# A change to a kernel

A Trainium2 kernel in Tile. Each change is traced through the code before it is run; then its result is given, and at the end why.

## The inputs

From the reference program:

~~~python
D_MODEL = 1024
BATCH = 1
SEQ = 256
DEPTH = 2
N_MIXERS = 2
ROPE_THETA = 500000.0
ROT_DIM = 16
Q_BLOCK = 128
NORM_EPS = 1e-6
NEG_INF = -1e30
DA_HEAD_DIM = 64
DA_V_DIM = 2 * DA_HEAD_DIM
DA_HEADS = D_MODEL // DA_V_DIM
NSA_HEAD_DIM = 64
NSA_HEADS = D_MODEL // NSA_HEAD_DIM
NSA_KV_GROUPS = 2
NSA_HEADS_PER_GROUP = NSA_HEADS // NSA_KV_GROUPS
NSA_CMP_BLOCK = 32
NSA_CMP_STRIDE = 16
NSA_CMP_HIDDEN = 4 * NSA_HEAD_DIM
NSA_SEL_BLOCK = 64
NSA_TOP_N = 16
NSA_WINDOW = 512
NSA_FORCE = 1e4
NSA_IN_DIM = NSA_HEADS * NSA_HEAD_DIM + 6 * NSA_KV_GROUPS * NSA_HEAD_DIM + 3 * NSA_HEADS
MOE_GROUPS = 4
MOE_EXPERTS_PER_GROUP = 8
MOE_EXPERTS = MOE_GROUPS * MOE_EXPERTS_PER_GROUP
MOE_TOP_K = 2
MOE_HIDDEN = D_MODEL // 4
HEAD_DIM = 64
D_MIX = D_MODEL
GROUP_W = D_MIX // 4
N_HEADS_A = GROUP_W // HEAD_DIM
N_HEADS_B = GROUP_W // HEAD_DIM
N_GROUPS_C = 4
N_GROUPS_D = 4
MOBA_BLOCK = 256
MOBA_TOPK = 3
QBLOCK = 128
ROPE_DIM = HEAD_DIM // 4
SGU_CHUNK = 128
D_FF = 2816
def setup_inputs(seed=0):
    out = dict(first_inputs(seed))
    for name, value in second_inputs(seed + 1).items():
        if name != "x":
            out[name + "_2"] = value
    return out
def setup_inputs(seed=0):
    import zlib
    import numpy as np
    out = dict(_drawn_inputs(seed))
    spreads = {}
    factors = {'diff_lambda': 7.032,
     'diff_subln_g': 4.088,
     'nsa_cmp_pos': 27.484,
     'nsa_cmp_b1': 31.457,
     'moe_b_group': 22.791,
     'moe_b_expert': 22.981,
     'b_forget_2': 64.0,
     'sgu_ln_g_2': 8.0,
     'sgu_ln_b_2': 31.315,
     'sgu_b_2': 3.593,
     'conv_b_2': 6.704,
     'pool_scale_2': 3.676}
    for name, (base, spread) in spreads.items():
        noise = np.random.default_rng([zlib.crc32(name.encode()), seed]).standard_normal(out[name].shape)
        drawn = base * np.exp(spread * noise) if base else spread * noise
        out[name] = __import__('jax').numpy.asarray(drawn.astype(out[name].dtype))
    for name, factor in factors.items():
        out[name] = (out[name] * factor).astype(out[name].dtype)
    return out
~~~

## The kernel

This version passes the check below. Parts that the changes do not touch are left out, as marked.

~~~python
import math
from contextlib import ExitStack
import numpy as np
import concourse.bass as bass
import concourse.tile as tile
from concourse import mybir
F32 = mybir.dt.float32
F32R = mybir.dt.float32r
BF16 = mybir.dt.bfloat16
I32 = mybir.dt.int32
U32 = mybir.dt.uint32
AF = mybir.ActivationFunctionType
OP = mybir.AluOpType
AX = mybir.AxisListType
PSUM = bass.MemoryType.PSUM
S = 256
D = 1024
KT = D // 128
# ... lines 19 to 23 left out
DFF = 2816
NE = 32
MAGIC = 12582912.0
RING, T1, T2 = 7, 9, 6
NSPLIT = 2
# ... lines 29 to 37 stand in the diff
                  ("ada_b1", 48), ("nsa_cmp_pos", 32), ("ln1_g_2", 16), ("ln1_b_2", 16), ("ln2_g_2", 16), (None, 256),
                  ("conv_b_2", 88), ("ln2_b_2", 16), ("final_g", 8), ("diff_subln_g", 1), ("nsa_cmp_b1", 4),
                  ("sgu_b_2", 8), (None, 384),
                  ("conv_w_2", 264), ("pool_scale_2", 4)):
    if _name is None:
# ... lines 43 to 47 left out
NS = 4
ND = NE - NS
# ... lines 50 to 54 left out
def _quad(rs, s=0):
    return [(32 * i, 32, r, s) for i, r in enumerate(rs)]
STATIC = [_pair(ND, ND + 1), _pair(ND + 2, ND + 3)]
PASSES = [_quad(range(8, 12)), _quad(range(12, 16)), _quad(range(24, 28)), _heavy(0), _pair(5, 6),
          _quad(range(16, 20)), _pair(3, 4), _heavy(1), _quad(range(20, 24)), [(0, 64, 2, 0), (64, 32, 2, 64), (96, 32, 7, 0)]]
REST = [[_heavy(0, 128), _heavy(1, 128), [(0, 64, 2, 96), (64, 32, 2, 160)]],
        [_pair(3, 4, 64), [(0, 32, 5, 64), (32, 32, 6, 64), (64, 32, 7, 32), (96, 32, 8, 32)],
         _quad(range(9, 13), 32), _quad(range(13, 15), 32)],
        [x for e in range(ND, NE) for x in (_heavy(e, 64), [(0, 64, e, 192)])]]
REST_RANKS = [(0, 3), (3, 15), (ND, NE)]
def shape_constants():
    p = np.arange(128)
    cf = np.zeros((128, C_END), np.float32)
    cf[:, C_ID:C_ID + 128] = np.eye(128)
    cf[:, C_NEG:C_NEG + 128] = np.where(p[None, :] > p[:, None], np.float32(NEG), 0)
    cf[:, C_UINC:C_UINC + 128] = p[:, None] <= p[None, :]
    inv_freq = (np.float32(500000.0) ** (-np.arange(0, 16, 2, dtype=np.float32) / np.float32(16))).astype(np.float32)
    pos = np.arange(S, dtype=np.float32)
    ang = pos[:, None] * inv_freq[None, :]
    cos, sin = np.cos(ang).astype(np.float32), np.sin(ang).astype(np.float32)
# ... lines 75 to 81 stand in the diff
    cf[:, C_KR:C_KR + 32] = np.where(e < NS, -16384 * (1 + e), 31 - e)
    cf[:, C_KC:C_KC + 64] = np.where(q % 32 < NS, -16384 * (1 + q % 32), 31 - q % 32)
    cf[:, C_EC] = p % 32
    cf[:, C_CAP:C_CAP + 32] = CAP
    cf[:, C_M8:C_M8 + 8] = p[:, None] % 8 == np.arange(8)[None, :]
    cf[:, C_G8:C_G8 + 240] = np.arange(240)[None, :] == 112 + p[:, None] // 8
    tq = p[:, None] + np.arange(2)[None, :] * 128
    n = np.arange(16)
    ok = (16 * n[None, None, :] + 31 <= tq[:, :, None]) & (n < 15)
    cf[:, C_CMPN:C_CMPN + 32] = np.where(ok, 0, np.float32(NEG)).reshape(128, 32)
    cf[:, C_CMPM:C_CMPM + 32] = ok.reshape(128, 32)
    cf[:, C_BLK:C_BLK + 8] = (p[:, None] // 16) == np.arange(8)[None, :]
    cf[:, C_LSEL:C_LSEL + 4] = (p[:, None] < 8) & (p[:, None] % 4 == np.arange(4)[None, :])
    t = np.arange(S)
    band = np.zeros((S, 4, S), np.float32)
    for g, win in enumerate(POOL_WINDOWS):
        cnt = np.minimum(t + 1, win).astype(np.float32)
        d = t[None, :] - t[:, None]
        band[:, g] = np.where((d >= 0) & (d < win), 1 / cnt[None, :], 0) - (d == 0)
    b = np.zeros((128, 4, 384), np.float32)
    b[:, :, :256] = band[:128]
    b[:, :, 256:] = band[128:, :, 128:]
    return {"const_f": cf, "const_band": b.reshape(128, 1536)}
def emit(tc, A, out, dbg=None):
# ... lines 106 to 108 left out
    with ctx:
        cons = ctx.enter_context(tc.tile_pool(name="cons", bufs=1))
        wp = ctx.enter_context(tc.tile_pool(name="wp", bufs=RING))
        sp = ctx.enter_context(tc.tile_pool(name="sp", bufs=2))
        hp = ctx.enter_context(tc.tile_pool(name="hp", bufs=8))
        tp = ctx.enter_context(tc.tile_pool(name="tp", bufs=2))
        ps = ctx.enter_context(tc.tile_pool(name="ps", bufs=4, space=PSUM))
        def con(shape, name, dt=F32):
            return cons.tile(shape, dt, name=name, tag=name)
        def heap(shape, name, dt=F32):
            return hp.tile(shape, dt, name=name, tag="heap")
        def tmp(shape, name, dt=F32, bufs=None):
            n = int(np.prod(shape[1:])) * (2 if dt == BF16 else 4)
            if n > 1024:
                assert n <= 2048, (name, n)
                return tp.tile(shape, dt, name=name, tag="t2k", bufs=T2)
            if n > 384:
                return tp.tile(shape, dt, name=name, tag="t1k", bufs=T1)
            return tp.tile(shape, dt, name=name, tag=name, bufs=bufs or 2)
        def bank(shape, name, tag="ps", dt=F32):
            return ps.tile(shape, dt, name=name, tag=tag, bufs=4)
# ... lines 130 to 132 left out
        mm = nc.tensor.matmul
        def copy(o, i, eng=0):
            if eng == 0:
                act(o, i, AF.Copy)
            else:
                dve.tensor_copy(o, i)
        vec = heap([128, N_VEC, 128], "vec")
        pool.memset(vec[:, 0, :], 0.0)
        pool.memset(vec[:, 1:, :], 0.0)
        cf = con([128, C_END], "cf")
        nc.sync.dma_start(cf, A["const_f"])
        xn = heap([128, 2, D], "xn")
        pi = con([128, 2], "posi", I32)
        lam = tmp([128, 4, 64], "lam")
        def vload(name, src, eng=nc.sync):
            r0 = VEC_ROWS[name]
            n = src.shape[0]
            while n:
                t, r = divmod(r0, 128)
                m = min(n, 128 - r)
                eng.dma_start(vec[r:r + m, t, :], src[src.shape[0] - n:src.shape[0] - n + m, :])
# ... lines 154 to 173 left out
        ident = cf[:, C_ID:C_ID + 128]
        identb = con([128, 128], "identb", BF16)
# ... lines 176 to 179 left out
        ustrb = con([128, 128], "ustrb", BF16)
        dve.tensor_sub(ustrb, uinc, ident)
        onesb = con([128, 128], "onesb", BF16)
        dve.memset(onesb, 1.0)
        ones = con([128, 1], "ones")
# ... lines 185 to 205 left out
        for k2 in range(KT // 2):
# ... lines 207 to 212 left out
        def wload(src, shape, name="w"):
# ... lines 214 to 225 left out
        def split(w, shape, n=NSPLIT, eng=(dve,) * 8):
# ... lines 227 to 247 left out
        def proj_nat(hh, hl, W, groups, evac, fill=None, fine=0):
            for c0, n in groups:
                for half in range(2):
                    w = wload(kp(W[512 * half:512 * half + 512, c0:c0 + n]), [128, 4, n])
                    fresh = fine > 0
                    wh, wl = first_split(w, [128, 4, n], fine == 1) if fresh else split(w, [128, 4, n])
                    fine -= 1
                    if half == 0:
                        pt = [bank([128, n], "pn", "acc") for _ in range(2)]
# ... lines 257 to 270 left out
        def proj_T(hh, hl, chunk, evac, take, korder=tuple(range(KT))):
            for j in range(4):
# ... lines 273 to 275 left out
                ps_ = [p[:, 0, :], p[:, 1, :] if j < 3 else bank([128, S], "pT", "acc")]
# ... lines 277 to 300 left out
        def ada(i, v):
            box = []
            def step(c):
# ... lines 304 to 314 left out
                row = tmp([128, 256], "adarow")
# ... lines 316 to 324 left out
        def preload(func, after):
            d = tmp([128, 1], "preload")
            act(d, after, func, scale=0.0, bias=ones)
        def moments(n, place, both=True):
            sums, seen = {}, []
            def add(eng, name, x):
# ... lines 331 to 365 left out
        def rsqrt(x, scale, eps, name="rt"):
            shape = list(x.shape)
# ... lines 368 to 385 left out
        def rows(*cols):
# ... lines 387 to 391 left out
        def affine(o, x, scale, bias, on_dve):
            if on_dve:
                dve.tensor_scalar(o, x, scale, bias, op0=OP.mult, op1=OP.add)
            else:
                act(o, x, AF.Identity, scale=scale, bias=bias)
# ... lines 397 to 430 left out
        def rope_tables():
# ... lines 432 to 441 left out
            c3 = math.floor((2 * math.pi - c1 - c2) * 2 ** 27) / 2 ** 27
# ... lines 443 to 459 left out
        def scores(qT, kz, tag):
            s1 = bank([128, 2, 256], "s1", tag)
            mm(s1, qT[:, 128:256], kz, start=True, stop=False, skip_group_check=True)
            s0 = bank([128, 2, 128], "s0", tag)
# ... lines 464 to 507 left out
        def diff_lambda():
# ... lines 509 to 512 left out
            le = tmp([128, 2], "lame")
# ... lines 514 to 517 left out
        def diff_attention(hh, hl, lamf, gate, fill, before_out):
# ... lines 519 to 540 left out
            def head_scores(h):
                s0, s1 = scores(qT[:, h, :], kz[h // 4][:, h % 4, :, :], "acc")
# ... lines 543 to 566 left out
            prev = None
            for h in range(8):
                cur = head_scores(h)
                if prev is not None:
                    head_out(h - 1, prev)
                prev = cur
# ... lines 573 to 593 left out
        def nsa_attention(hh, hl, gate, fill, before_out):
# ... lines 595 to 597 left out
            KZ = heap([128, 2, 2, S], "nkz")
            tc.keep_in_program_order(pool.memset(KZ, 0.0))
            XK = heap([128, 2, 1024], "ncx")
            X = XK[:, 0].rearrange("p (j m c) -> p j m c", j=2, m=16)
# ... lines 602 to 629 left out
            for j in range(2):
# ... lines 631 to 635 left out
                for g in range(2):
                    for half in range(2):
                        rows = slice(64 * half, 64 * half + 64)
# ... lines 639 to 693 left out
            gv = gt.rearrange("p b g h c -> p b (g h c)")
# ... lines 695 to 703 left out
            for b in range(2):
# ... lines 705 to 709 left out
                dve.tensor_add(sc, p.rearrange("p h g n -> p g h n"),
                               cf[:, None, None, C_CMPN + 16 * b:C_CMPN + 16 * b + 16].to_broadcast(bc))
                mx = tmp([128, 2, 8], "cmx")
                dve.tensor_reduce(mx, sc, axis=AX.X, op=OP.max)
                dve.tensor_sub(sc, sc, mx[:, :, :, None].to_broadcast(bc))
                act(sc, sc, AF.Exp)
                dve.tensor_mul(sc, sc, cf[:, None, None, C_CMPM + 16 * b:C_CMPM + 16 * b + 16].to_broadcast(bc))
                sm = tmp([128, 2, 8], "csm")
                dve.tensor_reduce(sm, sc, axis=AX.X, op=OP.add)
                dve.tensor_scalar(sm, sm, 1e-30, None, op0=OP.max)
                dve.reciprocal(sm, sm)
                dve.tensor_mul(sm, sm, gt[:, b, :, :, 0])
                dve.tensor_mul(sc, sc, sm[:, :, :, None].to_broadcast(bc))
                p2 = bank([128, 2, 128], "pct")
                for g in range(2):
                    nc.tensor.transpose(p2[:, g, :], sc[:, g].rearrange("p h n -> p (h n)"), ident)
                dve.tensor_copy(PcT[:, :, b * 128:(b + 1) * 128], p2)
            oh, ol = hilo(None, [128, 8, S], "no")
            def head_scores(h, g):
                s0, s1 = scores(qT[:, h, :], KZ[:, g], "acc")
                mask(s0, s1)
                p0, p1, r = softmax(s0, s1)
# ... lines 732 to 734 left out
            def pair_out(h, pp):
# ... lines 736 to 752 left out
                act(oh[:, h, :], po, AF.Copy)
                dve.tensor_sub(ol[:, h, :], po, oh[:, h, :])
            for h in range(8):
                pp = [head_scores(h, g) for g in range(2)]
                if h == 7:
                    preload(AF.Sqrt, pp[1][1][:, 1, 0:1])
# ... lines 759 to 769 left out
        def router_loads(i):
            wr[i] = con([128, KT, LG], "wr")
            br_[i] = con([128, LG], "br")
            pool.memset(wr[i], 0.0)
            pool.memset(br_[i], -3e38)
# ... lines 775 to 779 left out
            nc.sync.dma_start(br_[i][:, 8:LG], bass.AP(tensor=be.tensor, offset=be.offset, ap=[[0, 128], [1, 32]]))
        def top8(x, name):
            v = tmp([128, 2, 8], name + "v", bufs=1)
            j = tmp([128, 2, 8], name + "i", U32, bufs=1)
            for b in range(2):
# ... lines 785 to 793 stand in the diff
        def eload(w, name, i, e, eng, **kw):
            kt = 2 if name == "down" else KT
            w = w.rearrange("p (k f) -> p k f", k=kt)
            eng.dma_start(w, A["moe_w_" + name][i, e].rearrange("e (p k) f -> p (e k) f", k=kt), **kw)
            return w
        def static_loads(i):
            ring = slots("w", RING) + slots("heap", 3)
            keys = [(nm, e) for P in STATIC for nm in ("gate", "up") for _, _, e, _ in P]
            keys += [("down", e) for P in STATIC for _, _, e, _ in P]
            return ring, {(nm, r): eload(w, nm, i, slice(r - ND, r - ND + 1), nc.sync)
                          for w, (nm, r) in zip(ring, keys)}
        def router(i):
# ... lines 806 to 808 left out
            for c, v in ((0, a), (1, sh)):
                dve.tensor_mul(B8[:, :, c, :], v[:, :, None].to_broadcast([128, KT, 8]),
                               cf[:, None, C_M8:C_M8 + 8].to_broadcast([128, KT, 8]))
            pa = bank([128, 2, 8], "pa2")
            for k in range(KT):
                mm(pa, cf[:, C_G8 + 112 - 16 * k:C_G8 + 240 - 16 * k], B8[:, k], start=(k == 0), stop=(k == KT - 1))
            as2 = tmp([128, 2, 8], "as2", bufs=1)
            dve.tensor_copy(as2, pa)
            wra = tmp([128, KT, LG], "wra")
            dve.tensor_mul(wra, wr[i], a[:, :, None].to_broadcast([128, KT, LG]))
            pb = bank([128, LG], "plb")
            for k in range(KT):
                mm(pb, sh[:, k:k + 1].to_broadcast([128, 128]), wr[i][:, k, :], start=(k == 0), stop=(k == KT - 1))
            lgb = tmp([128, LG], "lgb", bufs=1)
            dve.tensor_add(lgb, pb, br_[i])
            box = []
            squares = moments(1, lambda: [(box[0][:, :, LG], False)])
            def take(k):
                if not box:
                    box.append(bank([128, 2, LG + 1], "plg"))
                pl = box[0]
                for b in range(2):
                    mm(pl[:, b, 0:LG], XT[:, k, 128 * b:128 * b + 128], wra[:, k, :], start=(k == 0 and b == 0),
                       stop=(k == KT - 1), skip_group_check=True)
                squares(k)
            return as2, lgb, box, take
        def moe(i, gate, prepared):
            as2, lgb, (pl,), _ = prepared
            ring, statics = static_loads(i)
            rt = rstd(pl[:, :, LG], EPS)
            lg = tmp([128, 2, LG], "lg", bufs=1)
            for b in range(2):
                dve.scalar_tensor_tensor(lg[:, b, :], pl[:, b, 0:LG], rt[:, b:b + 1], lgb, op0=OP.mult, op1=OP.add)
            hn = [heap([128, 2, D], f"hn{s}", F32R) for s in "hl"]
            xs = heap([128, 2, D], "xs")
            for b in range(2):
                for c in range(2):
                    p = bank([128, 512], "phn")
                    for q in range(4):
                        nc.tensor.transpose(p[:, q * 128:(q + 1) * 128], XT[:, 4 * c + q, b * 128:(b + 1) * 128], ident)
                    pv = p.rearrange("t (p k) -> t k p", k=KT)
                    hv, lv, xv = (x[:, b, :].rearrange("t (k p) -> t k p", k=KT)[:, :, 64 * c:64 * c + 64]
                                  for x in (*hn, xs))
# ... lines 852 to 876 stand in the diff
            mm(pq[:, 0:32], onesb[0:1, 0:64], keyb[:, 0:32], start=False, stop=True, skip_group_check=True)
            for b in range(2):
                mm(pq[:, 32:33], memb[:, b].rearrange("p c e -> p (c e)"), b32[:, 0:1], start=False, stop=False,
                   skip_group_check=True)
            mm(pq[:, 32:33], keyb[:, 32:96], onesb[0:1, 0:1], start=False, stop=True, skip_group_check=True)
            for b in range(2):
                mm(pq[:, 33:34], memb[:, b].rearrange("p c e -> p (c e)"), onesb[:, 0:1], start=False, stop=(b == 1),
# ... lines 884 to 889 left out
            dve.tensor_reduce(erank, krow, axis=AX.X, op=OP.add)
            Q2 = tmp([64, 64], "Q2", bufs=1)
            dve.tensor_scalar(Q2, cf[0:64, C_IB:C_IB + 64], erank, None, op0=OP.is_equal)
            pid = bank([1, 2, 32], "pid")
            mm(pid[:, 0, :], cf[0:64, C_EC:C_EC + 1], Q2[:, 0:32], start=True, stop=True, skip_group_check=True)
            mm(pid[:, 1, :], kcol[:, 1:2], Q2[:, 0:32], start=False, stop=True, skip_group_check=True)
            ids = tmp([1, 2, 32], "ids", I32, bufs=1)
            dve.tensor_copy(ids, pid)
            short = tmp([1, 32], "short", bufs=1)
            dve.tensor_sub(short, pid[:, 1, :], cf[0:1, C_CAP:C_CAP + 32])
            over = tmp([1, 4], "over", bufs=1)
            for c, (lo, hi) in enumerate([(0, NE)] + REST_RANKS):
                dve.tensor_reduce(over[:, c:c + 1], short[:, lo:hi], axis=AX.X, op=OP.max)
# ... lines 903 to 1011 stand in the diff
                return nc.values_load(ids[0:1, c, r:r + 1], engines=[engine], min_val=0, max_val=(NE - 1, S)[c],
                                      skip_runtime_bounds_check_because="a place in a permutation of the experts, or a"
                                      " number of tokens")
            slot = [0]
            ring_order = []
            def load(nm, r):
                if (nm, r) in statics:
                    return statics[nm, r]
                if slot[0] == 0:
                    new = slots("whi", 2) + slots("wlo", 2)
# ... lines 1022 to 1026 left out
                slot[0] += 1
                SP = mybir.EngineType.SP
                if r >= ND:
                    return eload(w, nm, i, slice(r - ND, r - ND + 1), nc.sync)
                kw = {"cond": reg(1, r, SP) > 0} if r >= COND else {}
                return eload(w, nm, i, bass.ds(reg(0, r, SP), 1), nc.sync, **kw)
# ... lines 1033 to 1046 stand in the diff
                    dve.memset(p, 0.0)
                w = [{r: load(nm, r) for r in experts(blocks)} for nm in ("gate", "up")]
                tiles = [id(x.tensor) for y in w for x in y.values()]
                assert len(set(tiles)) == len(tiles)
                for g in range(2):
                    for k in range(KT):
# ... lines 1053 to 1058 stand in the diff
                yl = tmp([128, 512], "yl", F32R)
                act(yh, p, AF.Copy)
                dve.tensor_sub(yl, p, yh)
                for mq in range(4):
                    m = 4 * dh + mq
                    c = slice(128 * mq, 128 * mq + 128)
                    mm(acc[m // 2][:, m % 2, :], yl[:, c], PT, start=(not started[0] and m % 2 == 0), stop=False,
                       skip_group_check=True)
                    mm(acc[m // 2][:, m % 2, :], yh[:, c], PT, start=False, stop=last, skip_group_check=True)
                started[0] = started[0] or dh == 1
            def hidden_T(a):
                pa = bank([128, 2, 128], "paT")
                for f in range(2):
                    nc.tensor.transpose(pa[:, f, :], a[:, f, :], ident)
# ... lines 1073 to 1075 left out
            def down(P, last):
                blocks, a, PT = P
                if last:
                    preload(AF.Sqrt, a[:, 0, 0:1])
                wd = {r: load("down", r) for r in experts(blocks)}
                aT = hidden_T(a)
                for dh in range(2):
                    p = bank([128, 512], "py")
                    if covered(blocks) < 128:
                        dve.memset(p, 0.0)
                    for f in range(2):
                        for row, M, r, s0 in blocks:
                            mm(p[row:row + M, :], aT[:, f, row:row + M], wd[r][:, f, 512 * dh:512 * dh + 512],
                               start=(f == 0), stop=(f == 1), skip_group_check=True)
                    scatter(p, dh, PT, last)
                    if last:
                        for m in range(4 * dh, 4 * dh + 4):
                            ev(m, acc[m // 2][:, m % 2, :])
# ... lines 1094 to 1100 stand in the diff
                    return eload(rest_w[0], nm, i, e, pool)
                p = bank([128, 2, 256], "pgu")
                if covered(blocks) < 128:
                    dve.memset(p, 0.0)
                for g, nm in enumerate(("gate", "up")):
                    for e in experts(blocks):
                        w = rload(nm, e)
                        for row, M, r, s0 in blocks:
                            for k in range(KT if r == e else 0):
                                mm(p[row:row + M, g, :], hg[:, k, row:row + M], w[:, k, :],
                                   start=(g == 0 and k == 0), stop=(k == KT - 1), skip_group_check=True)
                _, a, PT = glu(P, p)
                aT = hidden_T(a)
                py = [bank([128, 512], "py") for _ in range(2)]
                if covered(blocks) < 128:
                    for p in py:
                        dve.memset(p, 0.0)
                for e in experts(blocks):
                    w = rload("down", e)
                    for row, M, r, s0 in blocks:
                        for dh in range(2 if r == e else 0):
                            for f in range(2):
                                mm(py[dh][row:row + M, :], aT[:, f, row:row + M], w[:, f, 512 * dh:512 * dh + 512],
                                   start=(f == 0), stop=(f == 1), skip_group_check=True)
                for dh in range(2):
                    scatter(py[dh], dh, PT, False)
# ... lines 1127 to 1156 stand in the diff
            return rstd(p, EPS)
        def dump(name):
            if name in dbg:
                nc.sync.dma_start(dbg[name], XT)
        def ln_scale(p):
# ... lines 1162 to 1167 left out
            dve.scalar_tensor_tensor(mu, mu, -1.0, rt, op0=OP.mult, op1=OP.mult)
            return rt, mu
        def layer_norm(p, g, b):
            rt, mu = ln_scale(p)
            r, r1 = rows(rt), rows(mu)
            hh, hl = hilo(None, [128, KT, S], "f")
            for k in range(KT):
# ... lines 1175 to 1178 left out
                affine(x, x, g[:, k:k + 1], b[:, k:k + 1], k % 2)
                pool.tensor_sub(hl[:, k, :], x, hh[:, k, :])
            return hh, hl
        def last_norm():
            p, moment = ln_moments()
            on = heap([128, 2, D], "on")
            gb = heap([128, 2, D], "gb")
            for i, nm in enumerate(("ln2_g_2", "ln2_b_2")):
                bcast(gb[:, i, :], A[nm][DEPTH - 1], D)
            def take(k):
                moment(k)
                t = bank([128, 2, 128], "pon")
                for b in range(2):
                    nc.tensor.transpose(t[:, b, :], XT[:, k, b * 128:(b + 1) * 128], ident)
                copy(on[:, :, 128 * k:128 * k + 128], t, 0)
            def finish():
                rt, mu = ln_scale(p)
                for i in range(4):
                    b, c = i // 2, slice(512 * (i % 2), 512 * (i % 2) + 512)
                    x = on[:, b, c]
                    affine(x, x, rt[:, b:b + 1], mu[:, b:b + 1], False)
# ... lines 1200 to 1203 left out
        def add_scaled(m, p):
            dve.scalar_tensor_tensor(XT[:, m, :], XT[:, m, :], ALPHA, p, op0=OP.mult, op1=OP.add)
# ... lines 1206 to 1208 left out
        def second_small(l):
            bfc, lng, lnb = con([128, 4], "bfc"), con([128, 256], "lng"), con([128, 256], "lnb")
            swT, pwz = con([128, 4, 128], "swT"), con([128, 2, 128], "pwz")
# ... lines 1212 to 1221 left out
            def finish():
                p = bank([128, 4, 128], "psw")
                for g in range(4):
                    nc.tensor.transpose(p[:, g, :], sw[:, g, :], ident)
                dve.tensor_mul(swT, p, uinc[:, None, :].to_broadcast([128, 4, 128]))
            return finish
        def mixer(l, hh, hl, rt=None):
            W = A["w_in_2"][l]
            bfc, lng, lnb, swT, pwz = second[l]
            qk2 = heap([128, 2, 2, 512], "mqk")
            qk, qkb = qk2[:, 0], qk2[:, 1]
            vq = heap([128, 2048], "mvq")
# ... lines 1234 to 1300 left out
            def gating():
                gu = gz[:, :, 0:256]
                v = gz[:, :, 256:512].rearrange("p b (g c) -> p b g c", c=64)
                b4 = [128, 2, 4, 64]
# ... lines 1305 to 1327 left out
                pt = bank([128, 2, S], "ptr")
# ... lines 1329 to 1353 left out
            def pair_scores(j):
                s0, s1 = scores(qT[:, j, :], kz[:, j, :, :], "ps")
# ... lines 1356 to 1382 left out
            prev = pair_scores(0)
# ... lines 1384 to 1389 left out
            for j in range(1, 4):
                cur = pair_scores(j)
                pair_out(j - 1, prev)
                prev = cur
# ... lines 1394 to 1400 left out
        def ffn(l, hh, hl):
# ... lines 1402 to 1412 left out
            def up(j):
                W = []
                for side in range(2):
                    c0 = DFF * side + 256 * j
                    w = wload(kp(Wu[:, c0:c0 + 256]), [128, KT, 256])
                    W.append((first_split(w, [128, KT, 256], side == 1) if j == 0 else split(w, [128, KT, 256])) + (bank([128, 2, S], "pup"),))
                sides = [(k, side) for side in range(2) for k in range(KT)]
                for parts, order in ([(0, 1), sorted(sides)], [(2,), sides]) if j == 0 else ([(0, 1, 2), sides],):
                    for k, side in order:
                        wh, wl, p = W[side]
                        for m in range(2):
                            c = slice(m * 128, m * 128 + 128)
                            mm3(p[:, m, :], wh[:, k, c], wl[:, k, c], hh[:, k, :], hl[:, k, :], k == 0 and m == 0,
                                k == KT - 1, parts)
                u = [[conv(W[side][2][:, m, :], (DFF * side) // 128 + 2 * j + m, f"cv{side}{m}") for m in range(2)]
                     for side in range(2)]
                ah = tmp([128, 2, S], "fah", F32R)
                al = tmp([128, 2, S], "fal", F32R)
                for m in range(2):
                    act(u[0][m], u[0][m], AF.Silu)
                    dve.tensor_mul(u[0][m], u[0][m], u[1][m])
                    act(ah[:, m, :], u[0][m], AF.Copy)
                    dve.tensor_sub(al[:, m, :], u[0][m], ah[:, m, :])
                if j == NJ - 1:
                    preload(AF.Sqrt, al[:, 1, 0:1])
                return ah, al
            def down(j, P, take=None):
                ah, al = P
                w = wload(kp(Wd[256 * j:256 * j + 256, :]), [128, 2, D])
                wh, wl = split(w, [128, 2, D], eng=(pool, dve) if take else (dve, dve))
                ms = (0, 2, 4, 6, 1, 3, 5, 7)
                order = [(f, m) for m in ms for f in range(2)] if take else [(f, m) for f in range(2) for m in range(KT)]
                for f, m in order:
                    c = slice(128 * m, 128 * m + 128)
                    mm3(acc[m // 2][:, m % 2, :], wh[:, f, c], wl[:, f, c], ah[:, f, :], al[:, f, :],
                        j == 0 and f == 0 and m % 2 == 0, bool(take) and f == 1)
                    if take and f == 1:
                        add_scaled(m, acc[m // 2][:, m % 2, :])
                        if m:
                            take(ms[ms.index(m) - 1])
            prev = None
            for j in range(NJ):
                cur = up(j)
                if prev is not None:
                    down(j - 1, prev)
                prev = cur
# ... lines 1459 to 1521 left out
        for k2 in range(KT // 2):
# ... lines 1523 to 1554 left out
~~~

## The check

Each version is built for the chip and then run in the instruction-level simulator with its race detector on. The run must end, and the outputs must be finite and agree with the reference within bounds. A version can fail by a data race, a semaphore race, a deadlock, NaN or inf, wrong values, a read of memory that it has not written, or a refusal by the build. The simulator fills memory that was never written with NaN and refuses most reads of bytes that still belong to an earlier tile. Tile gives a tile its slot at its first write; tiles of one tag take their slots in the order in which the code first writes them, while other ready work may be reordered; a deadlock over slots is found when the kernel is built. The race detector takes semaphore waits and drains, with what follows from them, as order. Queue order serves between TensorE's matmuls and transposes, except in the row-tile case below; on another engine it does not order a compute instruction's write after an earlier compute instruction's read, whatever the distance. It also counts as data races, when nothing orders them, two engines on one PSUM bank and 32-partition quadrant, reads included; two matmuls from different row tiles of one tiling mode into one bank and quadrant; and two Pool instructions in which different Q7 cores both read or both write the same 16 partitions, the cores being counted from each operand's start partition. A wait on an engine's compute instruction covers its earlier compute instructions. Most reads of SBUF or PSUM bytes last written under another tensor's name are refused, padding included.

## Change 1, to the kernel above

~~~diff
--- before.py
+++ after.py
@@ -29,9 +29,10 @@
 LG = 40
 TAIL = 9
 COND = 16
+IFAT = 1
 POOL_WINDOWS = (2, 4, 8, 16)
 C_ID, C_NEG, C_UINC, C_CS, C_INVF, C_IOTA, C_CMPN, C_CMPM, C_BLK, C_LSEL, C_IB, C_KR, C_KC, C_EC, C_CAP, C_M8, C_G8, C_END = \
-    np.cumsum([0, 128, 128, 128, 64, 8, 256, 32, 32, 8, 4, 64, 32, 64, 1, 32, 8, 240]).tolist()
+    np.cumsum([0, 128, 128, 128, 64, 8, 257, 32, 32, 8, 4, 64, 32, 64, 1, 32, 8, 240]).tolist()
 VEC_ROWS = {}
 _row = 0
 for _name, _n in (("c", 8), ("ada_b0", 48), ("norm_g", 32), (None, 128),
@@ -75,7 +76,7 @@
     cs = np.stack([np.concatenate([cos, cos], 1), np.concatenate([-sin, sin], 1)], 1)
     cf[:, C_CS:C_CS + 64] = cs.reshape(2, 128, 32).transpose(1, 0, 2).reshape(128, 64)
     cf[:, C_INVF:C_INVF + 8] = inv_freq
-    cf[:, C_IOTA:C_IOTA + 256] = np.arange(256)
+    cf[:, C_IOTA:C_IOTA + 257] = np.arange(257)
     q = np.arange(64)
     cf[:, C_IB:C_IB + 64] = np.where(p[:, None] // 32 == q[None, :] // 32, q[None, :] % 32, -1)
     e = np.arange(32)
@@ -785,9 +786,7 @@
                 dve.max(v[:, b, :], x[:, b, :])
             for b in range(2):
                 dve.max_index(j[:, b, :], v[:, b, :], x[:, b, :])
-            f = tmp([128, 2, 8], name + "f", bufs=1)
-            dve.tensor_copy(f, j)
-            return v, f
+            return v, j
         def slots(tag, n):
             return [{"w": wp, "whi": sp, "wlo": sp, "heap": hp}[tag].tile([128, 2048], F32, name="ew", tag=tag)
                     for _ in range(n)]
@@ -852,25 +851,28 @@
                     act(xv, pv, AF.Copy, scale=rt[:, b:b + 1])
                     act(hv, xv, AF.Copy)
                     pool.tensor_sub(lv, xv, hv)
-            iota = cf[:, C_IOTA:C_IOTA + 256]
-            gv, gf = top8(lg[:, :, 0:8], "tg")
+            iota = cf[:, C_IOTA:C_IOTA + 257]
+            gv, gi = top8(lg[:, :, 0:8], "tg")
             other = tmp([128, 2, 4], "other", bufs=1)
-            for b in range(2):
-                dve.tensor_scalar(other[:, b, :], iota[:, 0:4], gf[:, b, 0:1], -3e38, op0=OP.not_equal, op1=OP.mult)
+            dve.tensor_tensor(other, iota[:, None, 0:4].to_broadcast([128, 2, 4]), gi[:, :, 0:1].to_broadcast([128, 2, 4]),
+                              op=OP.not_equal)
             le = tmp([128, 2, 32], "le", bufs=1)
             b4 = [128, 2, 4, 8]
-            dve.tensor_add(le.rearrange("p b (g e) -> p b g e", e=8),
-                           lg[:, :, 8:LG].rearrange("p b (g e) -> p b g e", e=8),
-                           other[:, :, :, None].to_broadcast(b4))
-            ev_, ef = top8(le, "te")
-            o1 = tmp([128, 2, 32], "o1", bufs=1)
-            memb = tmp([128, 2, 2, 32], "memb", BF16, bufs=1)
-            for b in range(2):
-                dve.tensor_scalar(o1[:, b, :], iota[:, 0:32], ef[:, b, 0:1], None, op0=OP.is_equal)
-            for c in range(2):
-                for b in range(2):
-                    dve.scalar_tensor_tensor(memb[:, b, c, :], iota[:, 0:32], ef[:, b, 1:2], o1[:, b, :],
-                                             op0=OP.is_equal, op1=OP.add)
+            dve.scalar_tensor_tensor(le.rearrange("p b (g e) -> p b g e", e=8), other[:, :, :, None].to_broadcast(b4), -3e38,
+                                     lg[:, :, 8:LG].rearrange("p b (g e) -> p b g e", e=8), op0=OP.mult, op1=OP.add)
+            ev_, ei = top8(le, "te")
+            b4 = [128, 2, 2, 32]
+            o12 = tmp(b4, "o12", bufs=1)
+            dve.tensor_tensor(o12, iota[:, None, None, 0:32].to_broadcast(b4), ei[:, :, 0:2, None].to_broadcast(b4),
+                              op=OP.is_equal)
+            memb = tmp(b4, "memb", BF16, bufs=1)
+            dve.tensor_add(memb, o12[:, :, 0:1, :].to_broadcast(b4), o12[:, :, 1:2, :].to_broadcast(b4))
+            pr = bank([128, 2, 32], "prank")
+            mm(pr[:, 0, :], ustrb, memb[:, 0, 0, :], start=True, stop=True, skip_group_check=True)
+            mm(pr[:, 1, :], onesb, memb[:, 0, 0, :], start=False, stop=False, skip_group_check=True)
+            mm(pr[:, 1, :], ustrb, memb[:, 1, 0, :], start=False, stop=True, skip_group_check=True)
+            rc = tmp(b4, "rc", bufs=1)
+            dve.scalar_tensor_tensor(rc[:, :, 0, :], pr, 1.0, memb[:, :, 0, :], op0=OP.add, op1=OP.mult)
             pq = bank([64, 40], "pcnt")
             for b in range(2):
                 mm(pq[:, 0:32], b32, memb[:, b, 0, :], start=(b == 0), stop=False, skip_group_check=True)
@@ -903,109 +905,114 @@
             overi = tmp([1, 4], "overi", I32, bufs=1)
             dve.tensor_scalar(over, over, 0.0, None, op0=OP.max)
             dve.tensor_copy(overi, over)
-            pr = bank([128, 2, 32], "prank")
-            mm(pr[:, 0, :], ustrb, memb[:, 0, 0, :], start=True, stop=True, skip_group_check=True)
-            mm(pr[:, 1, :], onesb, memb[:, 0, 0, :], start=False, stop=False, skip_group_check=True)
-            mm(pr[:, 1, :], ustrb, memb[:, 1, 0, :], start=False, stop=True, skip_group_check=True)
-            rc = tmp([128, 2, 2, 32], "rc", bufs=1)
-            dve.scalar_tensor_tensor(rc[:, :, 0, :], pr, 1.0, memb[:, :, 0, :], op0=OP.add, op1=OP.mult)
-            dve.tensor_scalar(rc[:, :, 0, :], rc[:, :, 0, :], -1.0, None, op0=OP.add)
             def covered(blocks):
                 return max(row + M for row, M, _, _ in blocks)
-            def one_hot(passes, Pb=None):
-                n = 128 * len(passes)
-                if Pb is None:
-                    Pb = tmp([128, 2, 256], "Pb", BF16)
+            rk = []
+            def one_hot(passes):
+                Pr = tmp([128, 2, 256], "Pr", F32R)
+                Pb = tmp([128, 2, 256], "Pb", BF16)
                 for i, blocks in enumerate(passes):
                     if covered(blocks) < 128:
-                        dve.memset(Pb[:, :, 128 * i + covered(blocks):128 * i + 128], 0.0)
-                    for row, M, r, s0 in blocks:
-                        for b in range(2):
-                            place = rk[:, b, r:r + 1] if Pb is not Pbs else rc[:, b, 0, r - ND:r - ND + 1]
-                            dve.tensor_scalar(Pb[:, b, 128 * i + row:128 * i + row + M], iota[:, s0:s0 + M], place, None,
-                                              op0=OP.is_equal)
-                Pr = tmp([128, 2, 256], "Pr", F32R)
-                act(Pr[:, :, 0:n], Pb[:, :, 0:n], AF.Copy)
+                        dve.memset(Pr[:, :, 128 * i + covered(blocks):128 * i + 128].bitcast(F32), 0.0)
+                    j = 0
+                    while j < len(blocks):
+                        row, M, r, s0 = blocks[j]
+                        n = 1
+                        while j + n < len(blocks) and blocks[j + n][1:] == (M, r + n, s0):
+                            n += 1
+                        place = rk[0][:, :, r:r + n] if rk else rc[:, :, 0, r - ND:r - ND + n]
+                        shape = [128, 2, n, M]
+                        dve.tensor_tensor(Pr[:, :, 128 * i + row:128 * i + row + n * M].rearrange("p b (r m) -> p b r m", m=M),
+                                          iota[:, None, None, 1 + s0:1 + s0 + M].to_broadcast(shape),
+                                          place[:, :, :, None].to_broadcast(shape), op=OP.is_equal)
+                        j += n
+                n = slice(0, 128 * len(passes))
+                act(Pb[:, :, n], Pr[:, :, n], AF.Copy)
                 return passes, Pb, Pr
-            def gather(hot, hg=None):
+            def gather(hot, hg=None, fresh=False):
                 passes, Pb, Pr = hot
                 n = 128 * len(passes)
-                if hg is None:
-                    hg = heap([128, KT, 256], "hg")
+                hg = hg or heap([128, KT, 256], "hg")
+                def place(p, k, part):
+                    for b in range(2):
+                        mm(p[:, k % 2, 0:n], hn[part][:, b, k * 128:(k + 1) * 128], Pr[:, b, 0:n],
+                           start=(b == 0 and part == 0 and k % 2 == 0), stop=(b == 1 and part == 1), skip_group_check=True)
+                ps_ = {}
+                for k2 in range(KT // 2 if fresh else 0):
+                    ps_[k2] = bank([128, 2, 256], "pg")
+                    for kk in range(2):
+                        place(ps_[k2], 2 * k2 + kk, 0)
                 for k2 in range(KT // 2):
-                    p = bank([128, 2, 256], "pg")
-                    for kk in range(2):
-                        k = 2 * k2 + kk
-                        for b in range(2):
-                            for part in range(2):
-                                mm(p[:, kk, 0:n], hn[part][:, b, k * 128:(k + 1) * 128], Pr[:, b, 0:n],
-                                   start=(b == 0 and part == 0), stop=(b == 1 and part == 1), skip_group_check=True)
-                    for kk in range(2):
-                        k = 2 * k2 + kk
-                        affine(hg[:, k, 0:n], p[:, kk, 0:n], as2[:, 0, k:k + 1], as2[:, 1, k:k + 1], kk == 1)
+                    p = ps_[k2] if fresh else bank([128, 2, 256], "pg")
+                    for k in range(2 * k2, 2 * k2 + 2):
+                        for part in range(1 if fresh else 0, 2):
+                            place(p, k, part)
+                    for k in range(2 * k2, 2 * k2 + 2):
+                        affine(hg[:, k, 0:n], p[:, k % 2, 0:n], as2[:, 0, k:k + 1], as2[:, 1, k:k + 1], k % 2 == 1)
                 return passes, Pb, hg
-            def weights(gathered):
+            def weights(i, blocks, Pb):
+                p = bank([128, 2, 128], "pPT", dt=BF16)
+                for b in range(2):
+                    nc.tensor.transpose(p[:, b, :], Pb[:, b, 128 * i:128 * i + 128], identb)
+                t = tmp([128, S], "PT", F32R)
+                act(t, p.rearrange("p b s -> p (b s)"), AF.Copy)
+                p = bank([128, 3], "pcw")
+                if covered(blocks) < 128:
+                    dve.memset(p, 0.0)
+                for b in range(2):
+                    for row, M, r, s0 in blocks:
+                        mm(p[row:row + M, :], Pb[:, b, 128 * i + row:128 * i + row + M], c3[0][:, b, r, :],
+                           start=(b == 0), stop=(b == 1), skip_group_check=True)
+                cws = tmp([128, 1], "cws", bufs=4)
+                dve.tensor_reduce(cws, p, axis=AX.X, op=OP.add)
+                return t, cws
+            def passes_of(gathered):
                 passes, Pb, hg = gathered
                 res = []
                 for i, blocks in enumerate(passes):
-                    rows = slice(128 * i, 128 * i + 128)
-                    p = bank([128, 2, 128], "pPT", dt=BF16)
-                    for b in range(2):
-                        nc.tensor.transpose(p[:, b, :], Pb[:, b, rows], identb)
-                    t = tmp([128, S], "PT", F32R)
-                    act(t, p.rearrange("p b s -> p (b s)"), AF.Copy)
-                    p = bank([128, 3], "pcw")
-                    if covered(blocks) < 128:
-                        dve.memset(p, 0.0)
-                    for b in range(2):
-                        for row, M, r, s0 in blocks:
-                            mm(p[row:row + M, :], Pb[:, b, 128 * i + row:128 * i + row + M], c3[:, b, r, :],
-                               start=(b == 0), stop=(b == 1), skip_group_check=True)
-                    cws = tmp([128, 1], "cws", bufs=4)
-                    dve.tensor_reduce(cws, p, axis=AX.X, op=OP.add)
-                    res.append((blocks, hg[:, :, rows], t, cws))
+                    w = (lambda i=i, blocks=blocks: weights(i, blocks, Pb)) if blocks in STATIC else \
+                        (lambda w=weights(i, blocks, Pb): w)
+                    res.append((blocks, hg[:, :, 128 * i:128 * i + 128], w))
                 return res
-            Pbs = con([128, 2, 256], "Pbs", BF16)
-            P = gather(one_hot(STATIC, Pbs))
-            eg = tmp([128, 2, 8], "eg", bufs=1)
-            dve.tensor_sub(eg, lg[:, :, 0:8], gv[:, :, 0:1].to_broadcast([128, 2, 8]))
-            act(eg, eg, AF.Exp)
-            pt = tmp([128, 2], "ptop", bufs=1)
-            dve.tensor_reduce(pt, eg[:, :, 0:4], axis=AX.X, op=OP.add)
-            dve.reciprocal(pt, pt)
-            e2 = tmp([128, 2], "e2", bufs=1)
-            dve.tensor_sub(e2, ev_[:, :, 1], ev_[:, :, 0])
-            act(e2, e2, AF.Exp)
-            den = tmp([128, 2], "den", bufs=1)
-            dve.tensor_scalar(den, e2, 1.0, None, op0=OP.add)
-            dve.reciprocal(den, den)
-            wt = tmp([128, 2, 2], "wt", bufs=1)
-            dve.tensor_mul(wt[:, 0, :], den, pt)
-            dve.tensor_mul(wt[:, 1, :], wt[:, 0, :], e2)
-            o2 = tmp([128, 2, 32], "o2", bufs=1)
-            dve.tensor_sub(o2, memb[:, :, 0, :], o1)
-            for b in range(2):
-                dve.tensor_scalar(o1[:, b, :], o1[:, b, :], wt[:, 0, b:b + 1], None, op0=OP.mult)
-                dve.scalar_tensor_tensor(rc[:, b, 1, :], o2[:, b, :], wt[:, 1, b:b + 1], o1[:, b, :], op0=OP.mult,
-                                         op1=OP.add)
-            prT = bank([64, 2, 128], "prcT")
-            for b in range(2):
-                nc.tensor.transpose(prT[:, b, :], rc[:, b].rearrange("p c e -> p (c e)"), ident)
-            rcT = tmp([64, 2, 128], "rcT")
-            act(rcT, prT, AF.Copy)
-            prs = bank([128, 2, 2, 32], "prs")
-            for b in range(2):
-                mm(prs[:, b].rearrange("p c e -> p (c e)"), rcT[:, b, :], Q2, start=True, stop=True,
-                   skip_group_check=True)
-            rk = tmp([128, 2, 32], "rk", bufs=1)
-            dve.tensor_copy(rk, prs[:, :, 0, :])
-            c3 = tmp([128, 2, 32, 3], "c3", BF16, bufs=1)
-            rem = tmp([128, 2, 32], "rem", bufs=1)
-            dve.tensor_copy(rem, prs[:, :, 1, :])
-            for c in range(3):
-                dve.tensor_copy(c3[:, :, :, c], rem)
-                if c < 2:
-                    dve.tensor_sub(rem, rem, c3[:, :, :, c])
+            P = passes_of(gather(one_hot(STATIC), fresh=True))
+            c3 = []
+            def ordered():
+                eg = tmp([128, 2, 8], "eg", bufs=1)
+                dve.tensor_sub(eg, lg[:, :, 0:8], gv[:, :, 0:1].to_broadcast([128, 2, 8]))
+                act(eg, eg, AF.Exp)
+                pt = tmp([128, 2], "ptop", bufs=1)
+                dve.tensor_reduce(pt, eg[:, :, 0:4], axis=AX.X, op=OP.add)
+                dve.reciprocal(pt, pt)
+                e2 = tmp([128, 2], "e2", bufs=1)
+                dve.tensor_sub(e2, ev_[:, :, 1], ev_[:, :, 0])
+                act(e2, e2, AF.Exp)
+                den = tmp([128, 2], "den", bufs=1)
+                dve.tensor_scalar(den, e2, 1.0, None, op0=OP.add)
+                dve.reciprocal(den, den)
+                wt = tmp([128, 2, 2], "wt", bufs=1)
+                dve.tensor_mul(wt[:, :, 0], den, pt)
+                dve.tensor_mul(wt[:, :, 1], wt[:, :, 0], e2)
+                preload(AF.Silu, e2[:, 0:1])
+                dve.tensor_mul(o12, o12, wt[:, :, :, None].to_broadcast([128, 2, 2, 32]))
+                dve.tensor_add(rc[:, :, 1, :], o12[:, :, 0, :], o12[:, :, 1, :])
+                prT = bank([64, 2, 128], "prcT")
+                for b in range(2):
+                    nc.tensor.transpose(prT[:, b, :], rc[:, b].rearrange("p c e -> p (c e)"), ident)
+                rcT = tmp([64, 2, 128], "rcT")
+                act(rcT, prT, AF.Copy)
+                prs = bank([128, 2, 2, 32], "prs")
+                for b in range(2):
+                    mm(prs[:, b].rearrange("p c e -> p (c e)"), rcT[:, b, :], Q2, start=True, stop=True,
+                       skip_group_check=True)
+                rk.append(tmp([128, 2, 32], "rk", bufs=1))
+                dve.tensor_copy(rk[0], prs[:, :, 0, :])
+                c3.append(tmp([128, 2, 32, 3], "c3", BF16, bufs=1))
+                rem = tmp([128, 2, 32], "rem", bufs=1)
+                dve.tensor_copy(rem, prs[:, :, 1, :])
+                for c in range(3):
+                    dve.tensor_copy(c3[0][:, :, :, c], rem)
+                    if c < 2:
+                        dve.tensor_sub(rem, rem, c3[0][:, :, :, c])
             acc = [bank([128, 2, S], "acc", "acc") for _ in range(4)]
             started = [False]
             def reg(c, r, engine):
@@ -1033,14 +1040,15 @@
             def experts(blocks):
                 return list(dict.fromkeys(b[2] for b in blocks))
             def glu(P, p):
-                blocks, hg, PT, cws = P
+                blocks, _, weighed = P
+                PT, cws = weighed()
                 sg = tmp([128, 256], "sg")
                 act(sg, p[:, 0, :], AF.Silu)
                 a = tmp([128, 2, 128], "aa")
                 dve.scalar_tensor_tensor(a.rearrange("r f p -> r p f"), sg.rearrange("r (p f) -> r p f", f=2), cws,
                                          p[:, 1, :].rearrange("r (p f) -> r p f", f=2), op0=OP.mult, op1=OP.mult)
                 return blocks, a, PT
-            def up(P):
+            def up(P, between=None):
                 blocks, hg = P[:2]
                 p = bank([128, 2, 256], "pgu")
                 if covered(blocks) < 128:
@@ -1053,6 +1061,8 @@
                         for row, M, r, s0 in blocks:
                             mm(p[row:row + M, g, :], hg[:, k, row:row + M], w[g][r][:, k, :],
                                start=(g == 0 and k == 0), stop=(k == KT - 1), skip_group_check=True)
+                if between:
+                    between()
                 return glu(P, p)
             def scatter(p, dh, PT, last):
                 yh = tmp([128, 512], "yh", F32R)
@@ -1094,7 +1104,7 @@
                         for m in range(4 * dh, 4 * dh + 4):
                             take(m)
             def rest(blocks):
-                P = weights(gather(one_hot([blocks]), rest_hg))[0]
+                P = passes_of(gather(one_hot([blocks]), rest_hg))[0]
                 hg = P[1]
                 def rload(nm, r):
                     e = slice(r - ND, r - ND + 1) if r >= ND else bass.ds(reg(0, r, mybir.EngineType.Pool), 1)
@@ -1127,30 +1137,29 @@
             def flag(c):
                 return nc.values_load(overi[0:1, c:c + 1], min_val=0, max_val=S,
                                       skip_runtime_bounds_check_because="a number of tokens")
-            rest_hg = heap([128, KT, 256], "hg")
-            rest_w = slots("heap", 1)
             for m2 in range(4):
                 mm(acc[m2], identb, ustrb[:, 0:1].to_broadcast([128, 512]), start=True, stop=False,
                    skip_group_check=True)
             started[0] = True
-            with tc.If(flag(0) > 0):
-                for c, group in enumerate(REST):
-                    with tc.If(flag(c + 1) > 0):
-                        for blocks in group:
-                            rest(blocks)
             todo = STATIC + PASSES
-            preload(AF.Silu, ones)
-            P = weights(P)
             prev = None
             for j in range(len(todo)):
                 if len(P) == 1 and j + 1 < len(todo):
                     hot = one_hot(todo[j + 1:j + 3])
-                cur = up(P.pop(0))
+                cur = up(P.pop(0), None if j else ordered)
                 if not P and j + 1 < len(todo):
-                    P = weights(gather(hot))
+                    P = passes_of(gather(hot))
                 if prev is not None:
                     down(prev, False)
                 prev = cur
+                if j == IFAT:
+                    rest_hg = heap([128, KT, 256], "hg")
+                    rest_w = slots("heap", 1)
+                    with tc.If(flag(0) > 0):
+                        for c, group in enumerate(REST):
+                            with tc.If(flag(c + 1) > 0):
+                                for blocks in group:
+                                    rest(blocks)
             ev = add_gated(gate)
             p, take = rms_moments()
             down(prev, True)
~~~

### Trace

1. Hunks in order.
 - Constants: `IFAT = 1`; the iota width goes 256 to 257.
 - `shape_constants`: iota filled with 0..256.
 - `top8`: returns the U32 index tile `j`, with no F32 copy.
 - Routing: `other`, `le`, `o12`, `memb` become wide DVE operations; `prank` and `rc` move ahead of `pcnt`, and the -1 on `rc` goes.
 - Main hunk: `one_hot` writes `Pr` first and copies to `Pb`; `Pbs` goes; `gather` gains `fresh`; `weights` is per pass, deferred for `STATIC`; gating sits in `ordered`; `rk` and `c3` become lists.
 - `glu`/`up`: call `weighed()` and `between()`.
 - `rest` and the driver loop: the If blocks move to the end of j = 1, with `rest_hg` and `rest_w` allocated there.

2. Constants. Seventeen widths plus the leading 0 give eighteen offsets for eighteen names. Later columns shift by one F32, still 4-byte aligned. Growth is 4 bytes per partition while the `con` tile `Pbs` (1024 bytes) leaves.

3. Is the U32 operand legal and right? `dve.tensor_tensor(o12, iota..., ei[:, :, 0:2, None]..., op=OP.is_equal)` mixes F32 and U32 streams. The Trainium skill's VectorE page says compute is FP32 internally and integers are converted, exactly below 2^24; indices are at most 31. `max_index` writes `j` under the same name before the read. Shapes: `[128,2,2,1]` broadcast to `[128,2,2,32]`, three free dims, the count that the old `tensor_add` with `b4` had.

4. Masking values. `other` is now 1.0 or 0.0, and `other * -3e38 + lg` equals the old sum. -3e38 plus a modest logit stays under the FP32 limit. `memb[:, b, c]` is the sum of both one-hots for either c, as before; 0 and 1 are exact in BF16.

5. Does dropping the -1 agree with the compare? `rc` is (rank+1)*member, so 0 means absent and 1..256 a place. The compare uses `iota[:, None, None, 1 + s0:1 + s0 + M]`. For `s0 = 0, M = 64` it reads 1..64, so 0 never matches; for `s0 = 192, M = 64` it reads 193..256, the last column of the 257. `rk` passes through `Q2`, a 0/1 permutation, which keeps these integers. The two ends match.

6. Grouping in `one_hot`. `_quad(range(8, 12))`: j=0 has (0,32,8,0); the next three tails are (32,9,0), (32,10,0), (32,11,0), so n = 4 and columns 0..127 are written, rearranged as (4,32). The last pass `[(0,64,2,0),(64,32,2,64),(96,32,7,0)]` gives n = 1 three times. In `REST`, 5 and 6 merge at s0=64, then 7 and 8 at s0=32. `[(0, 64, 2, 96), (64, 32, 2, 160)]` covers 96, and the memset through `.bitcast(F32)` fills 96..127 of `Pr` before ACT copies it to `Pb`. Every column read has been written, under its own tensor.

7. Which place tile is read? For `STATIC`, `rk` is empty, so `rc[:, :, 0, r - ND:...]` is read, indices 0..3, as the old branch did. Its writer is the moved `scalar_tensor_tensor` on `pr`. At j=0 the length of `P` is 2, so `one_hot` is not called; `up` runs `ordered`, filling `rk` and `c3`. At j=1 the length is 1 and `one_hot(todo[2:4])` finds `rk`. Deferred `weights` reads `c3[0]` in `glu`, after `between()`. For later passes the default argument evaluates at once, with `c3` present. No empty list is indexed.

8. `fresh` accumulation flags. Bank k2=0: k=0, part 0, b=0 has start and clears the whole bank; b=1 adds. k=1, part 0, b=0 has no start: its columns 256.. have clear bits, so it overwrites, then b=1 adds. Part 1 adds to both. The PSUM page supports this: `first_mm` once per bank and quadrant, disjoint columns. k2=3 repeats with k=6,7. In the other mode, k odd starts after k even ends and its bits are still clear. Sums are whole.

9. Four `pg` banks at once against four `ps` slots. No other `ps` tile is first written between the parts; `prank`, `pcnt` and `pid` end in reads that do not depend on `pg`. At the second trip each bank is evacuated by its affines. During `ordered`, `pgu` holds one, `prcT` and `prs` two, and both end before `pPT` and `pcw` must both be held. No cycle.

10. Bank sharing: the even affine runs on ACT, the odd on DVE, both reading one bank. It is one tensor, and same-bank accesses of two engines within a tensor are serialized. The `prs` reads are DVE only.

11. Gating values. `wt[:, :, 0]` and `wt[:, :, 1]` are indexed b then c; broadcasting over e multiplies `o12[b,c,e]`. The sum into `rc[:, :, 1, :]` equals the old one. `memb` consumed `o12` before the in-place multiply. `preload(AF.Silu, e2[:, 0:1])` reads a written tile.

12. Heap at the If: eight slots. At worst the three static weight tiles stay for the ring, plus two `hn`, the new `hg`, `rest_hg`, `rest_w`: eight. The static `hg` ends with `up` at j=1, and `xs` ended with its `lv` reads. Whether the ring reuses those three is in omitted lines 1022–1026, but eight fits either way. Before the If, at `gather(hot)`: 3 + 2 + 2 hg + perhaps `xs` is eight.

13. Tag t1k, nine slots. `o12` and `rc` are 512 bytes each, so both go here, then `Pb`, `rcT`, `PT`, `sg`, `aa`, `Pb`, `PT`: nine; by the tenth `o12` has had its last read in `ordered`. Across the If two pending `PT`, one `PT` and one `aa` of `prev` live: four. A rest block needs at most `Pb`, `PT`, `sg`, `aa` and perhaps the transposed tile: five, total nine. `cws` holds two of four. Would strict rotation meet a live `PT` inside the If? Slots are described as coming from a free pool, so released ones serve.

14. The If's accumulation: `started[0] = True` and the zero matmuls still precede the loop; `ustrb` column 0 is p<=0 minus the diagonal, all zero. The rest scatter adds without start and without stop, before the last `down`. `flag` reads `overi`, written long before. Addition order changes only rounding.

15. Weighing: no value, bank or lifetime fault stands. The riskiest new access is slots held across the If at j = 1, closed by four live t1k tiles plus five within nine, and eight heap tiles in eight. Next is the F32 memset of an F32R tile, which occurs only in `REST` blocks and writes zero. The forecast is a pass, with remaining doubt over slot pressure.

Verdict before the run: it passes the check (chance of passing: 77 in 100).

### Result

The version deadlocked.

~~~text
DeadlockException: Deadlock detected!
Tile lf_c_16166 (needed by I-16167, InstMemset from kernel.py::1298) is waiting for a slot of tag 'lf_c' (without tag= or offset=, a tile's tag is its name) of pool 'tp' (bufs=1); all of that tag's slots are held by lf_c_12853.
Tile pwz_14053 (needed by I-14054, InstMemset from kernel.py::1222) is waiting for a slot of tag 'pwz' (without tag= or offset=, a tile's tag is its name) of pool 'cons' (bufs=1); all of that tag's slots are held by pwz_1493.
Tile Pb_2361 (needed by I-2351, BassTileConditionalBlock from kernel.py::1158) is waiting for a slot of tag 't1k' of pool 'tp' (bufs=9); only 4 of that tag's slots are held (by PT_2213, PT_2274, PT_2290, aa_2224), but this control-flow block can't start until as many are free as its body uses.
Tile w_6358 (needed by I-6359, InstDMACopy from kernel.py::216) is waiting for a slot of tag 'w' (without tag= or offset=, a tile's tag is its name) of pool 'wp' (bufs=7); all of that tag's slots are held by ew_1908, ew_1909, ew_1910, ew_1911, ew_1912, ew_1913, ew_1914.
Tile bfc_14049 (needed by I-14055, InstDMACopy from kernel.py::1217) is waiting for a slot of tag 'bfc' (without tag= or offset=, a tile's tag is its name) of pool 'cons' (bufs=1); all of that tag's slots are held by bfc_1489.
Tile lng_14050 (needed by I-14056, InstDMACopy from kernel.py::1217) is waiting for a slot of tag 'lng' (without tag= or offset=, a tile's tag is its name) of pool 'cons' (bufs=1); all of that tag's slots are held by lng_1490.
Tile lnb_14051 (needed by I-14057, InstDMACopy from kernel.py::1217) is waiting for a slot of tag 'lnb' (without tag= or offset=, a tile's tag is its name) of pool 'cons' (bufs=1); all of that tag's slots are held by lnb_1491.
If the tiles on a line above must be live at the same time, raise bufs= for their tag or give some of them another tag.
  line 1560, in kernel: with tile.TileContext(nc) as tc:
~~~

## Trying a fix

The deciding line is `Pb_2361`'s: the conditional block needs `t1k` slots, and four of nine are held. `PT_2213` and `aa_2224` belong to pass 1, whose `down` follows only at j = 2; `PT_2274` and `PT_2290` are made by `passes_of(gather(hot))`, which calls `weights` at once for passes outside `STATIC`. The body holds 15 rest blocks with at least four `t1k` tiles each, so it likely claims all nine; step 13 counted one block's peak. The moved If set this off; the other lines likely queue behind it. The repair must leave the tag empty there: run both pending `down` calls first, and `one_hot` and `gather` afterwards. This also frees the two held `cws` of four. Raising `T1` would leave `cws`, and the body might claim more.

~~~diff
--- before.py
+++ after.py
@@ -1145,13 +1145,11 @@
             prev = None
             for j in range(len(todo)):
-                if len(P) == 1 and j + 1 < len(todo):
+                if len(P) == 1 and j + 1 < len(todo) and j != IFAT:
                     hot = one_hot(todo[j + 1:j + 3])
                 cur = up(P.pop(0), None if j else ordered)
-                if not P and j + 1 < len(todo):
-                    P = passes_of(gather(hot))
-                if prev is not None:
+                if j == IFAT:
                     down(prev, False)
-                prev = cur
-                if j == IFAT:
+                    down(cur, False)
+                    prev = cur = None
                     rest_hg = heap([128, KT, 256], "hg")
                     rest_w = slots("heap", 1)
@@ -1161,4 +1159,10 @@
                                 for blocks in group:
                                     rest(blocks)
+                    hot = one_hot(todo[j + 1:j + 3])
+                if not P and j + 1 < len(todo):
+                    P = passes_of(gather(hot))
+                if prev is not None:
+                    down(prev, False)
+                prev = cur
             ev = add_gated(gate)
             p, take = rms_moments()
~~~

At the If both static passes have been scattered, the static `Pb` has been read, and no later pass has begun, so no printed `t1k` or `cws` tile stays live. The heap then needs at most three ring tiles, two `hn`, `rest_hg` and `rest_w`: seven of eight. Two `down` loads now come before the If and before the next pass's loads; their ring slots rest on left-out lines. A second fault hidden by the deadlock is the larger doubt. Chance of passing: 77 in 100.

The patched version passed the check.

The run confirms that the If can start, and the whole version passes, with `IFAT = 1` kept; it was not run on a chip. The patch cures the fault. It gives up two overlaps at that trip: `down` of pass 1 after the next `up`, and `one_hot` and `gather` ahead of the If. Neither part was run alone, nor was `cws` shown to block. Another odd `IFAT` below 11 would also find `P` empty.

## Why change 1 failed

The rule comes from the message: a control-flow block "can't start until as many are free as its body uses". None of the held tiles could be released first: the last readers of `PT` are `scatter`'s matmuls into `acc`, which the body also writes before them, and the transposes that read `aa` write a `ps` bank first written after the block's own. The exact amount reserved is not printed; five slots did not suffice, and nine did, so it is not shown that the tag had to be empty. Before the change the If preceded the loop, `P = weights(P)` followed it, and the static `Pb` was the `con` tile `Pbs`, outside the tag.

On a chip. The build stops while the instructions are being ordered, so no program exists and nothing reaches a chip.

The trace in hindsight. Step 13 failed: "five, total nine" took the peak of one `rest` call as what the whole conditional must find free before it starts. The loops `for c, group in enumerate(REST)` and `for blocks in group` put 3 + 4 + 8 calls in one block. Slots do turn over inside it, since the patched version runs the same body with nine, so "released ones serve" is not itself the fault. The closing question of that step asked about rotation inside the If, not about whether the If could be entered. The printed order would have shown the risk: the next passes were weighed before the If, and `down` of `prev` came after it. Step 15 repeated the sum as its closing reason. Step 12's count of eight heap tiles is not contradicted, since the message lists no heap line.

To carry over. For a Tile control-flow block, list per pool tag the tiles first written before it whose last use cannot run before it, and compare the slots left free with what the whole body reserves, not with one inner call's peak.
